# A change to a kernel

A Trainium2 kernel in Tile. Each change is traced through the code before it is run; then its result is given, and at the end why.

## The inputs

From the reference program:

~~~python
D_MODEL = 1024
BATCH = 1
SEQ = 512
DEPTH = 2
MEM_TOKENS = 256
N_BRANCH = 4
BRANCH_DIM = 512
CONV_DIM = 512
CONV_WIDTH = 3
DSA_HEADS = 8
DSA_HEAD_DIM = 64
IDX_HEADS = 8
IDX_DIM = 64
TOPK_MAX = 256
Q_BLOCK = 128
HG_HEADS = 4
HG_DK = 128
HG_DV = 128
HG_CHUNK = 64
MEM_HEADS = 4
MEM_HEAD_DIM = 128
ROPE_THETA = 500000.0
ROT_DIM = DSA_HEAD_DIM // 4
FFN_DIM = ((8 * D_MODEL // 3 + 255) // 256) * 256
EPS = 1e-6
SPLIT_SIZES = (CONV_DIM, CONV_DIM, CONV_DIM,
               DSA_HEADS * DSA_HEAD_DIM, DSA_HEAD_DIM, DSA_HEAD_DIM,
               IDX_HEADS * IDX_DIM, IDX_DIM, IDX_HEADS,
               HG_HEADS * HG_DK, HG_HEADS * HG_DK, HG_HEADS * HG_DV, HG_HEADS * HG_DV,
               MEM_HEADS * MEM_HEAD_DIM,
               N_BRANCH * D_MODEL)
IN_COLS = sum(SPLIT_SIZES)
kernel_name = 'hybrid_gated_conv_dsa_hgrn2_mem'
_drawn_inputs = setup_inputs
def setup_inputs(seed: int = 0) -> dict:
    key = jax.random.key(seed)
    ks = jax.random.split(key, 20)
    f32 = jnp.float32
    def nrm(k, shape, scale):
        return jax.random.normal(k, shape, f32) * scale
    def gain(k, shape):
        return 1.0 + 0.02 * jax.random.normal(k, shape, f32)
    return {
        'x': nrm(ks[0], (BATCH, SEQ, D_MODEL), 1.0),
        'mem': nrm(ks[1], (BATCH, MEM_TOKENS, D_MODEL), 1.0),
        'positions': jnp.broadcast_to(jnp.arange(SEQ, dtype=jnp.int32), (BATCH, SEQ)),
        'norm_mix': gain(ks[2], (DEPTH, D_MODEL)),
        'w_in': nrm(ks[3], (DEPTH, D_MODEL, IN_COLS), D_MODEL ** -0.5),
        'conv_w': nrm(ks[4], (DEPTH, CONV_WIDTH, CONV_DIM), CONV_WIDTH ** -0.5),
        'dsa_q_norm': gain(ks[5], (DEPTH, DSA_HEAD_DIM)),
        'dsa_k_norm': gain(ks[6], (DEPTH, DSA_HEAD_DIM)),
        'hgrn_lower_bounds': nrm(ks[7], (DEPTH, HG_HEADS * HG_DK), 0.5),
        'hgrn_out_norm': gain(ks[8], (DEPTH, HG_DV)),
        'mem_norm': gain(ks[9], (D_MODEL,)),
        'mem_w_kv': nrm(ks[10], (DEPTH, D_MODEL, 2 * MEM_HEADS * MEM_HEAD_DIM), D_MODEL ** -0.5),
        'mem_q_norm': gain(ks[11], (DEPTH, MEM_HEAD_DIM)),
        'mem_k_norm': gain(ks[12], (DEPTH, MEM_HEAD_DIM)),
        'w_lift': nrm(ks[13], (DEPTH, N_BRANCH, BRANCH_DIM, D_MODEL), BRANCH_DIM ** -0.5),
        'w_out': nrm(ks[14], (DEPTH, D_MODEL, D_MODEL), D_MODEL ** -0.5),
        'norm_ffn': gain(ks[15], (DEPTH, D_MODEL)),
        'ffn_w_up': nrm(ks[16], (DEPTH, D_MODEL, 2 * FFN_DIM), D_MODEL ** -0.5),
        'ffn_w_down': nrm(ks[17], (DEPTH, FFN_DIM, D_MODEL), FFN_DIM ** -0.5),
    }
def setup_inputs(seed=0):
    import zlib
    import numpy as np
    out = dict(_drawn_inputs(seed))
    spreads = {}
    factors = {'dsa_q_norm': 8.0,
     'dsa_k_norm': 8.0,
     'hgrn_lower_bounds': 4.192,
     'hgrn_out_norm': 5.98,
     'mem_norm': 8.0,
     'mem_q_norm': 8.0,
     'mem_k_norm': 8.0,
     'norm_ffn': 2.704}
    for name, (base, spread) in spreads.items():
        noise = np.random.default_rng([zlib.crc32(name.encode()), seed]).standard_normal(out[name].shape)
        drawn = base * np.exp(spread * noise) if base else spread * noise
        out[name] = __import__('jax').numpy.asarray(drawn.astype(out[name].dtype))
    for name, factor in factors.items():
        out[name] = (out[name] * factor).astype(out[name].dtype)
    return out
~~~

## The kernel

This version passes the check below. Parts that the changes do not touch are left out, as marked.

~~~python
import math
from contextlib import ExitStack
from itertools import chain
import numpy as np
import concourse.bass as bass
import concourse.tile as tile
from concourse import mybir
from concourse.masks import make_identity
from concourse._compat import with_exitstack
F32 = mybir.dt.float32
F32R = mybir.dt.float32r
I32 = mybir.dt.int32
U8 = mybir.dt.uint8
AF = mybir.ActivationFunctionType
OP = mybir.AluOpType
AX = mybir.AxisListType
PSUM = bass.MemoryType.PSUM
P = 128
S = 512
NT = S // P
D = 1024
KD = D // P
DEPTH = 2
MEM = 256
HD = 64
ROT = 16
# ... lines 27 to 31 left out
ROPE_THETA = 500000.0
C_AX, C_AB, C_AC, C_DQ, C_DK, C_IQ, C_IK = 0, 512, 1024, 1536, 2048, 2176, 2688
C_GQ, C_GF, C_GI, C_GG, C_MQ, C_GATE = 2760, 3272, 3784, 4296, 4808, 5320
REPL = -3.0e38
NONC = -2.0e38
OFF = -1.0e30
AHEAD = 3000
EARLY = ["mmbcmmbmmbsccsmmcsssmsccbmb", "mmbmmbmmcbsccsmmcsssmsccbmb"]
MM_BUFS = 3
TR_BUFS = 3
# ... lines 42 to 48 stand in the diff
SPACER = 48
R1, R2 = 6, 3
def pieces(value, bits, count):
    out, rest = [], value
    for _ in range(count):
        e = math.floor(math.log2(rest))
        q = 2.0 ** (e - bits + 1)
        c = math.floor(rest / q) * q
        out.append(c)
        rest -= c
    return out + [float(np.float32(rest))]
@with_exitstack
def hybrid_trunk(ctx: ExitStack, tc: tile.TileContext, x, mem, positions, norm_mix, w_in, conv_w,
                 dsa_q_norm, dsa_k_norm, hgrn_lower_bounds, hgrn_out_norm, mem_norm, mem_w_kv,
                 mem_q_norm, mem_k_norm, w_lift, w_out, norm_ffn, ffn_w_up, ffn_w_down, out):
    nc = tc.nc
    act, dve, pe, pool = nc.scalar, nc.vector, nc.tensor, nc.gpsimd
    consts = ctx.enter_context(tc.tile_pool(name="consts", bufs=1))
    start = ctx.enter_context(ExitStack())
    state = ctx.enter_context(tc.tile_pool(name="state", bufs=1))
    wpool = ctx.enter_context(tc.tile_pool(name="weights", bufs=2))
    psx = ctx.enter_context(ExitStack())
    bank = {}
    def mixer_banks():
# ... lines 73 to 75 left out
        bank.update(mm=lambda: pm.tile([P, 512], F32, name="mm"),
                    at=lambda: pa.tile([P, 512], F32, name="at", bufs=AT_BUFS),
                    tr=lambda: pa.tile([P, 512], F32, name="tr", bufs=TR_BUFS))
    def ffn_banks():
# ... lines 80 to 82 left out
        turn = [0]
        def down():
            turn[0] ^= 1
            return pc.tile([P, 512], F32, name="AB"[turn[0]])
# ... lines 87 to 89 left out
    sp = start.enter_context(tc.tile_pool(name="start", bufs=1))
# ... lines 91 to 94 left out
    def A(dst, src, func, **kw):
        names = tables.get(func, ())
        name = table["set"] if table["set"] in names else next(iter(names), None)
        if name is not None and name != table["set"]:
            load = act.preload_act_table_set(name)
            for u in table["users"]:
                tc.add_manual_dep(load.ins, u.name, order, reason="table set")
            table.update(set=name, load=load.ins, users=[])
        i = act.activation(dst, src, func, **kw)
        if name is not None:
            tc.add_manual_dep(i.ins, table["load"].name, order, reason="table set")
            table["users"].append(i.ins)
        return i
    def mm_ps():
        return bank["mm"]()
    def at_ps():
        return bank["at"]()
    def tr_ps():
        return bank["tr"]()
    def f(ap):
        return ap.bitcast(F32)
    consts.tile([P, SPACER], F32, name="spacer")
    ident = consts.tile([P, P], F32, name="ident")
    make_identity(nc, ident)
    ones_d = consts.tile([P, P], F32, name="ones_d")
    dve.memset(ones_d, 1.0 / D)
    ones_h = consts.tile([P, P], F32, name="ones_h")
    dve.memset(ones_h, 1.0 / P)
    eps = consts.tile([P, 1], F32, name="eps")
    dve.memset(eps, EPS)
    half = consts.tile([P, 1], F32, name="half")
    dve.memset(half, -math.log(2.0))
    one = consts.tile([P, 1], F32, name="one")
    dve.memset(one, 1.0)
    neg = consts.tile([P, P], F32, name="neg")
    dve.memset(neg, NONC)
    causal_bias = consts.tile([P, P], F32, name="causal_bias")
    dve.memset(causal_bias, 0.0)
    pool.affine_select(causal_bias, causal_bias, pattern=[[-1, P]], compare_op=OP.is_ge, fill=OFF,
                       base=0, channel_multiplier=1)
    future = consts.tile([P, P], U8, name="future")
    dve.tensor_scalar(future, causal_bias, 0.0, None, op0=OP.is_lt)
    tri_f = sp.tile([P, P], F32, name="tri_f")
    dve.memset(tri_f, 1.0)
    pool.affine_select(tri_f, tri_f, pattern=[[1, P]], compare_op=OP.is_ge, fill=0.0, base=0,
                       channel_multiplier=-1)
    tri = consts.tile([P, P], U8, name="tri")
    dve.tensor_copy(tri, tri_f)
# ... lines 143 to 169 stand in the diff
    def g_mix(l, c):
        return prm[:, l * KD + c:l * KD + c + 1]
# ... lines 172 to 180 stand in the diff
    gq_b, gk_b = [], []
    for l in range(DEPTH):
        a = sp.tile([P, HD], F32, name=f"gq_raw{l}")
        nc.gpsimd.dma_start(a, bass.AP(tensor=dsa_q_norm.tensor, offset=dsa_q_norm.offset + l * HD,
                                       ap=[[0, P], [1, HD]]))
        g = consts.tile([P, HD], F32, name=f"gq{l}")
        dve.tensor_scalar(g, a, HD ** -0.5, None, op0=OP.mult)
        gq_b.append(g)
        b = consts.tile([P, HD], F32, name=f"gk{l}")
# ... lines 190 to 192 left out
    def rstd(dst, ms, y, a):
        A(y, ms, AF.Ln, bias=eps[:, 0:1])
        A(y, y, AF.Exp, scale=-0.5, bias=half[:, 0:1])
        A(a, y, AF.Square, scale=2.0)
        dve.scalar_tensor_tensor(a, ms, EPS, a, op0=OP.add, op1=OP.mult)
        dve.scalar_tensor_tensor(dst, a, 3.0, y, op0=OP.subtract, op1=OP.mult, reverse0=True)
    def rstd_into(dst, ms, scratch, n):
        rstd(dst, ms, scratch(n), scratch(n))
    def small(n, name="small", bufs=12):
        return consts.tile([P, 8], F32, name=name, bufs=bufs)[:, :n]
    def sigmoid(dst, z, e):
        A(e, z, AF.Abs)
        A(e, e, AF.Exp, scale=-1.0)
        A(e, e, AF.Ln, bias=one[:, 0:1])
        dve.scalar_tensor_tensor(e, z, 0.0, e, op0=OP.min, op1=OP.subtract)
        A(dst, e, AF.Exp)
    class Chunk:
# ... lines 210 to 217 stand in the diff
                e = min(kt, k + self.step)
                m = (e - k) * n
                hi, lo = (wpool.tile([P, 1024], F32R, name=nm, bufs=W_BUFS)[:, :m].rearrange("p (k n) -> p k n", n=n)
                          for nm in ("w_hi", "w_lo"))
                with tc.high_priority(offset=AHEAD):
                    behind(A(hi, raw[:, k:e], AF.Copy), "mt" if "w" in first else "mt3" if k else "prm")
                    dve.tensor_sub(lo, raw[:, k:e], f(hi))
                self.parts.append((range(k, e), hi, lo))
            first["w"] = True
        def at(self, k):
            hi, lo = self.parts[k // self.step][1:]
            return hi[:, k % self.step, :], lo[:, k % self.step, :]
        def tile(self, k, j):
            hi, lo = self.at(k)
            return hi[:, j * P:(j + 1) * P], lo[:, j * P:(j + 1) * P]
    def wchunk(src, kt, n):
        return Chunk(src, kt, n)
    def pair(a, k, s=slice(None)):
        return a[0][:, k, s], a[1][:, k, s]
    def features(w, a, js, k0=0, kt=None, pss=None):
        kt = w.kt if kt is None else kt
        pss = [mm_ps() for _ in js] if pss is None else pss
        for ks, _, _ in w.parts:
            for j, ps in zip(js, pss):
                for k in ks:
                    mm3(ps, w.tile(k, j), pair(a, k0 + k), k0 + k == 0, k0 + k == kt - 1)
        return pss
    def tokens(w, a, t, ps, k0=0, kt=None):
        kt = w.kt if kt is None else kt
        for k in range(k0, k0 + w.kt):
            mm3(ps, pair(a, k, slice(t * P, (t + 1) * P)), w.at(k - k0), k == 0, k == kt - 1)
    def mm3(ps, a, b, first, last, go_on=False):
        ah, al = a
        bh, bl = b
        pe.matmul(ps, ah, bh, start=first, stop=False, skip_group_check=go_on)
        pe.matmul(ps, ah, bl, start=False, stop=False, skip_group_check=go_on)
        pe.matmul(ps, al, bh, start=False, stop=last, skip_group_check=go_on)
    x_dram = nc.dram_tensor("x_spill", [P, KD, S], F32, kind="Internal").ap()
    kv_dram = [nc.dram_tensor(f"kv{l}", [P, 4, 2, 2, MEM], F32, kind="Internal").ap() for l in range(DEPTH)]
    def new_h():
        return (state.tile([P, KD, S], F32R, name="h_hi", bufs=1),
                state.tile([P, KD, S], F32R, name="h_lo", bufs=1))
    def h_chunk(h, ssq, c, gain, xs):
        A(h[0][:, c, :], xs, AF.Copy, scale=gain)
        dve.scalar_tensor_tensor(h[1][:, c, :], xs, gain, f(h[0][:, c, :]), op0=OP.mult, op1=OP.subtract)
# ... lines 263 to 275 left out
    def norm_feature(ssq):
        ps = tr_ps()
        pe.matmul(ps, ones_d, ssq, start=True, stop=True)
# ... lines 279 to 281 left out
    def norm_token(ssq):
        ps = tr_ps()
        for t in range(NT):
            pe.matmul(ps[:, t:t + 1], ssq[:, t * P:(t + 1) * P], ones_d[:, 0:1], start=True, stop=True)
# ... lines 286 to 288 left out
    def steps(*gens):
        gens = list(gens)
        while gens:
            for g in list(gens):
                if next(g, gens) is gens:
                    gens.remove(g)
    cos2 = consts.tile([P, NT, ROT], F32, name="cos2")
    sin2 = consts.tile([P, NT, ROT], F32, name="sin2")
    pos_i = sp.tile([NT, P], I32, name="pos_i")
    nc.gpsimd.dma_start(pos_i, positions.rearrange("b (c p) -> (b c) p", p=P))
    def rope_tables():
        rp = sp
        pos_f = rp.tile([NT, P], F32, name="pos_f")
        dve.tensor_copy(pos_f, pos_i)
        ps = tr_ps()
        pe.transpose(ps[:, :NT], pos_f, ident[:NT, :NT])
# ... lines 305 to 309 left out
        for j in range(ROT // 2):
            dve.tensor_scalar(r[:, :, j], pos, float(freq[j]), None, op0=OP.mult)
# ... lines 312 to 314 left out
        def nearest(dst, src, scale):
            dve.tensor_scalar(dst, src, scale, None, op0=OP.mult)
            dve.tensor_scalar(dst, dst, 1.5 * 2.0 ** 23, None, op0=OP.add)
            dve.tensor_scalar(dst, dst, -1.5 * 2.0 ** 23, None, op0=OP.add)
        n, q, qa, y2, sn, cs, t1 = (tt(f"rope{i}") for i in range(7))
        for period, bits, count in ((2 * math.pi * 4096, 7, 5), (math.pi / 2, 9, 3)):
            nearest(n, r, 1.0 / period)
            for c in pieces(period, bits, count):
                dve.scalar_tensor_tensor(r, n, -c, r, op0=OP.mult, op1=OP.add)
        nearest(q, n, 0.25)
        dve.scalar_tensor_tensor(q, q, -4.0, n, op0=OP.mult, op1=OP.add)
        dve.scalar_tensor_tensor(qa, q, -1.0, q, op0=OP.mult, op1=OP.max)
        dve.tensor_mul(y2, r, r)
        for dst, top in ((sn, 9), (cs, 10)):
            dve.tensor_scalar(dst, y2, -1.0 / (top * (top - 1)), 1.0, op0=OP.mult, op1=OP.add)
            for k in range(top - 2, 1, -2):
                dve.tensor_mul(dst, dst, y2)
                dve.tensor_scalar(dst, dst, -1.0 / (k * (k - 1)), 1.0, op0=OP.mult, op1=OP.add)
        dve.tensor_mul(sn, sn, r)
        dve.tensor_scalar(n, qa, -1.0, 2.0, op0=OP.mult, op1=OP.add)
        dve.tensor_mul(q, q, n)
        dve.tensor_scalar(qa, qa, -1.0, 1.0, op0=OP.mult, op1=OP.add)
        for d, u, v, op in ((sin2, sn, cs, OP.add), (cos2, cs, sn, OP.subtract)):
            dve.tensor_mul(y2, u, qa)
            dve.tensor_mul(t1, v, q)
            dve.tensor_tensor(y2, y2, t1, op=op)
            for hf in range(2):
                dve.tensor_copy(d[:, :, hf * 8:hf * 8 + 8], y2.rearrange("p (a b) -> p a b", b=ROT // 2))
    h = new_h()
    mem_ss = small(2, name="mem_ss", bufs=1)
    mem_r = small(2, name="mem_r", bufs=1)
    mem_sq = sp.tile([P, D], F32, name="mem_sq")
    mt = (sp.tile([P, KD, MEM], F32R, name="mt_hi"), sp.tile([P, KD, MEM], F32R, name="mt_lo"))
    mem_r2, mem_r8 = small(8, name="mem_r2", bufs=1), small(8, name="mem_r8", bufs=1)
    def mem_in_T():
# ... lines 350 to 364 stand in the diff
        dve.tensor_copy(mem_r8.rearrange("p (a b) -> p a b", b=4), mem_r[:, :, None].to_broadcast([P, 2, 4]))
# ... lines 366 to 375 stand in the diff
        for t in range(NT):
            behind(A(mem_sq, xin[:, t, :], AF.Square, scale=D ** -0.5, accum_out=xs[:, t:t + 1]), "mt")
        rstd_into(r_t, xs, small, NT)
        ps = tr_ps()
        for t in range(NT):
            diag = sp.tile([P, P], F32, name="diag", bufs=2)
            dve.tensor_scalar(diag, ident, r_t[:, t:t + 1], float(P), op0=OP.mult, op1=OP.mult)
            pe.matmul(ps[:, t * P:(t + 1) * P], ones_h, diag, start=True, stop=True)
        A(r_b, ps, AF.Copy)
        norms.extend((r_t, r_b))
        xc = sp.tile([P, KD, S], F32, name="xc")
        for c in range(KD):
            ps = tr_ps()
            for t in range(NT):
                pe.transpose(ps[:, t * P:(t + 1) * P], xin[:, t, c * P:(c + 1) * P], ident)
            A(xc[:, c, :], ps, AF.Copy)
            h_chunk(h, None, c, g_mix(0, c), xc[:, c, :])
            if c % 2:
                nc.scalar.dma_start(x_dram[:, c - 1:c + 1, :], xc[:, c - 1:c + 1, :])
                yield
    def mem_kv(l):
        kv = sp.tile([P, 4, 2, 2, MEM], F32R, name="kv", bufs=1)
        for half in range(2):
            pss = [mm_ps() for _ in range(2)]
            for k0 in (0, 4):
                w = wchunk(mem_w_kv[l][k0 * P:(k0 + 4) * P, half * 512:(half + 1) * 512], 4, 512)
                for ks, _, _ in w.parts:
                    for t in range(2):
                        for k in ks:
                            mm3(pss[t], pair(mt, k0 + k, slice(t * P, (t + 1) * P)), w.at(k),
                                k0 + k == 0, k0 + k == KD - 1)
                if k0 == 0:
                    yield
            if half:
                for t in range(2):
                    ps = pss[t].rearrange("p (h d) -> p h d", d=P)
                    hi, lo = (kv[:, :, 1, e, t * P:(t + 1) * P] for e in range(2))
                    with tc.high_priority(offset=AHEAD):
                        A(hi, ps, AF.Copy, scale=mem_r[:, t:t + 1])
                        dve.scalar_tensor_tensor(lo, ps, mem_r[:, t:t + 1], f(hi), op0=OP.mult, op1=OP.subtract)
            else:
                kus = [sp.tile([P, 4, P], F32, name="ku", bufs=2) for _ in range(2)]
                ms, r = small(8), small(8, "mk_r", 2)
                for t, ku in enumerate(kus):
                    with tc.high_priority(offset=AHEAD):
                        A(ku.rearrange("p a b -> p (a b)"), pss[t], AF.Copy)
                for t, ku in enumerate(kus):
                    sq = scratch512(S).rearrange("p (a b) -> p a b", b=P)
                    A(sq, ku, AF.Square, scale=P ** -0.5)
                    dve.tensor_reduce(ms[:, 4 * t:4 * t + 4], sq, axis=AX.X, op=OP.add)
                dve.tensor_mul(ms, ms, mem_r2)
                rstd_into(r, ms, small, 8)
                dve.tensor_mul(r, r, mem_r8)
                for t, ku in enumerate(kus):
                    dve.tensor_mul(ku, ku, r[:, 4 * t:4 * t + 4, None].to_broadcast([P, 4, P]))
                for q in range(2):
                    ps = tr_ps()
                    for j in range(2):
                        for t in range(2):
# ... lines 435 to 454 stand in the diff
    dve.tensor_sub(e1, a1, mx)
    A(e0, e0, AF.Exp)
    A(e1, e1, AF.Exp)
    dve.tensor_add(sm, e0, e1)
    dve.reciprocal(sm, sm)
    dve.tensor_mul(e0, e0, sm)
    dve.tensor_mul(e1, e1, sm)
    dve.tensor_add(e1, e0, e1)
    dve.tensor_sub(e1, e1, e0)
    dve.tensor_scalar(mx, e1, 2.0 ** -60, None, op0=OP.max)
    A(mx, mx, AF.Ln)
    dve.tensor_scalar(z0, e1, 0.0, OFF, op0=OP.is_le, op1=OP.mult)
    dve.tensor_add(llb, mx, z0)
    dve.tensor_scalar(nllb, llb, -1.0, None, op0=OP.mult)
    dve.tensor_scalar(inv, e1, -1.0, 1.0, op0=OP.mult, op1=OP.add)
    dve.tensor_scalar(inv, inv, 2.0 ** -60, None, op0=OP.max)
    dve.reciprocal(inv, inv)
    def mixer(l, h, norms, cm, cf):
# ... lines 473 to 475 left out
        dve.tensor_scalar(r8_t, r_t, 8 ** -0.5, None, op0=OP.mult)
# ... lines 477 to 482 left out
        def lift(n, y, merged, last=None):
            def gates(m):
                gw = wchunk(w_in[l][:, C_GATE + n * D + m * P:C_GATE + n * D + (m + 2) * P], KD, 256)
                gs = [gate_tile()[:, :S] for _ in range(2)]
                for g, ps in zip(gs, features(gw, h, (0, 1))):
# ... lines 488 to 491 left out
                    else:
                        A(g, g, AF.Tanh, scale=0.5)
# ... lines 494 to 496 left out
            for m in range(0, KD, 2):
                if look:
                    gs, ahead = ahead, gates(m + 2) if m + 2 < KD else None
# ... lines 500 to 503 left out
                for i in range(2):
                    g, pl = gs[i], pls[i]
                    with tc.high_priority(offset=AHEAD):
                        dst = merged[:, m + i, :] if n == 3 else g
                        if n == 1:
                            dve.scalar_tensor_tensor(dst, g, 2.0, pl, op0=OP.mult, op1=OP.mult)
                        else:
                            dve.scalar_tensor_tensor(dst, g, 1.0, pl, op0=OP.add, op1=OP.mult)
# ... lines 512 to 515 left out
                yield
        def pool_(name, side="right"):
            return tc.tile_pool(name=name, bufs=1, side=side, reuse_waits="tile")
# ... lines 519 to 524 left out
        def script(steps, gens):
            for c in steps:
                next(gens[c], None)
            for name, g in gens.items():
                if name != "s":
                    for _ in g:
                        pass
        def weave(main, back, ratio):
            for _ in main:
                for _ in range(ratio):
                    next(back, None)
            for _ in back:
                pass
        def conv_branch(y):
            for c2 in range(2):
                us = [gate_tile(), gate_tile()]
                w = wchunk(w_in[l][:, C_AX + c2 * 256:C_AX + (c2 + 1) * 256], KD, 256)
# ... lines 542 to 545 left out
                yield
                w = wchunk(w_in[l][:, C_AC + c2 * 256:C_AC + (c2 + 1) * 256], KD, 256)
                for j, ps in enumerate(features(w, h, (0, 1))):
# ... lines 549 to 553 left out
                    A(v, u[:, 0:S], AF.Copy, scale=g_conv(l, 0, c))
                    dve.scalar_tensor_tensor(v, u[:, 1:S + 1], g_conv(l, 1, c), v, op0=OP.mult, op1=OP.add)
                    dve.scalar_tensor_tensor(u[:, 2:], u[:, 2:], g_conv(l, 2, c), v, op0=OP.mult, op1=OP.add)
                    dve.tensor_mul(u[:, 2:], u[:, 2:], r_b)
                yield
                w = wchunk(w_in[l][:, C_AB + c2 * 256:C_AB + (c2 + 1) * 256], KD, 256)
                for j, ps in enumerate(features(w, h, (0, 1))):
# ... lines 561 to 563 left out
                    A(y[0][:, c, :], u, AF.Copy)
                    dve.tensor_sub(y[1][:, c, :], u, f(y[0][:, c, :]))
                yield
        def mem_branch(mp, y_m):
            r2 = small(NT, "r2", 1)
            dve.tensor_mul(r2, r_t, r_t)
            for q in range(2):
                w = wchunk(w_in[l][:, C_MQ + q * 256:C_MQ + (q + 1) * 256], KD, 256)
                kvs = []
                for j in range(2):
                    k = mp.tile([P, 2, MEM], F32R, name="mk", bufs=2)
                    nc.sync.dma_start(f(k), kv_dram[l][:, 2 * q + j, 0])
                    kvs.append(k)
                qgs, rss = [], []
                for j, pq in enumerate(features(w, h, (0, 1))):
                    qh = mp.tile([P, S], F32R, name="qg_hi", bufs=2)
# ... lines 580 to 588 stand in the diff
                    ms, rs = small(NT), small(NT, "mrs", 3)
                    dve.tensor_mul(ms, pm[:, :NT], r2)
                    rstd_into(rs, ms, small, NT)
                    dve.scalar_tensor_tensor(rs, rs, P ** -0.5, r_t, op0=OP.mult, op1=OP.mult)
                    qgs.append((qh, ql))
                    rss.append(rs)
                yield
                for j in range(2):
                    hh, rs, k = 2 * q + j, rss[j], kvs[j]
                    v = mp.tile([P, 2, MEM], F32R, name="mv", bufs=MV_BUFS)
                    nc.sync.dma_start(f(v), kv_dram[l][:, hh, 1])
                    for hf in range(2):
                        ps = at_ps()
                        for i in range(2):
                            s = slice((2 * hf + i) * P, (2 * hf + i + 1) * P)
# ... lines 604 to 608 left out
                        dve.tensor_mul(mx, mx, rs[:, 2 * hf:2 * hf + 2])
                        prs = []
                        for i in range(2):
                            p = mp.tile([P, MEM], F32, name="mprob", bufs=MP_BUFS)
                            A(p, ps[:, i * MEM:(i + 1) * MEM], AF.Exp, bias=mx[:, i:i + 1],
                              scale=rs[:, 2 * hf + i:2 * hf + i + 1], accum_out=sm[:, i:i + 1])
# ... lines 615 to 617 left out
                        for i, p in enumerate(prs):
                            dve.tensor_scalar(p, p, sm[:, i:i + 1], None, op0=OP.mult)
                            for b in range(2):
                                pe.transpose(pp[:, (2 * b + i) * P:(2 * b + i + 1) * P], p[:, b * P:(b + 1) * P], ident)
                        ph, pl = (mp.tile([P, 2, 2 * P], F32R, name=nm, bufs=1) for nm in ("mpt_hi", "mpt_lo"))
                        pp = pp.rearrange("p (a b) -> p a b", b=2 * P)
                        A(ph, pp, AF.Copy)
                        dve.tensor_sub(pl, pp, f(ph))
                        py = at_ps()[:, :2 * P]
# ... lines 627 to 629 left out
                        d = slice(hf * 2 * P, (hf + 1) * 2 * P)
                        A(y_m[0][:, hh, d], py, AF.Copy)
                        dve.tensor_sub(y_m[1][:, hh, d], py, f(y_m[0][:, hh, d]))
                        yield
        def values(hv):
            for q in range(2):
                w = wchunk(w_in[l][:, C_GI + q * 256:C_GI + (q + 1) * 256], KD, 256)
                for t in range(NT):
                    ps = mm_ps()[:, :256]
                    tokens(w, h, t, ps)
                    A(hv[:, t, q * 256:(q + 1) * 256], ps, AF.Copy, scale=r_t[:, t:t + 1])
                yield
        with pool_("dsa") as dp:
# ... lines 643 to 651 left out
            def attend(t, dp2, y_b):
                n = (t + 1) * P
                s = slice(t * P, (t + 1) * P)
                for q in range(2):
                    probs = []
                    for i in range(4):
                        ps = at_ps()[:, :n]
# ... lines 659 to 661 left out
                        dve.tensor_tensor_reduce(out=p, in0=ps, in1=biases[t], scale=-1.0, scalar=-OFF * 4,
                                                 op0=OP.add, op1=OP.min, accum_out=mx)
                        A(p, p, AF.Exp, bias=mx, scale=-1.0, accum_out=sm)
                        dve.reciprocal(sm, sm)
                        A(p, p, AF.Copy, scale=sm)
                        probs.append(p)
                    pt = dp2.tile([P, NT, S], F32, name="pt", bufs=PT_BUFS)
                    for b in range(t + 1):
                        pp = tr_ps()
                        for e in range(2):
                            for i in range(2):
                                pe.transpose(pp[:, (2 * e + i) * P:(2 * e + i + 1) * P],
                                             probs[2 * i + e][:, b * P:(b + 1) * P], ident)
                        A(pt[:, b, :], pp, AF.Copy)
# ... lines 676 to 681 left out
                    hi, lo = (y_b[x][:, 2 * q:2 * q + 2, s] for x in range(2))
                    A(hi, pv, AF.Copy)
                    dve.tensor_sub(lo, pv, f(hi))
                    yield
            with pool_("idx") as ip:
# ... lines 687 to 690 left out
                def rope(u, heads, t):
# ... lines 692 to 698 left out
                    hf = ROT // 2
                    dve.tensor_sub(v[:, :, 0:hf], a[:, :, 0:hf], b[:, :, hf:])
                    dve.tensor_add(v[:, :, hf:], a[:, :, hf:], b[:, :, 0:hf])
                def headnorm(u, heads, gain):
                    sq = ip.tile([P, 4, HD], F32, name="hn_sq", bufs=1)[:, :heads]
                    A(sq, u, AF.Square, scale=HD ** -0.5)
# ... lines 705 to 710 left out
                def heads_T(dst, h0, u, heads, t):
                    ps = tr_ps()[:, :heads * HD]
                    for i in range(heads // 2):
                        pe.transpose(ps[:, i * P:(i + 1) * P], u[:, i * P:(i + 1) * P], ident)
                    ps = ps.rearrange("p (a b) -> p a b", b=P)
                    s = slice(t * P, (t + 1) * P)
                    for e in range(2):
                        d = dst[:, h0 + e:h0 + heads:2, s]
                        src = ps[e * HD:(e + 1) * HD]
                        A(d[0:HD], src, AF.Copy)
                        dve.tensor_sub(d[HD:P], src, f(d[0:HD]))
                def unit(ps, t, c0, heads):
                    u = ip.tile([P, 4, HD], F32, name="unit", bufs=3)[:, :heads]
                    A(u.rearrange("p a b -> p (a b)"), ps[:, c0:c0 + heads * HD], AF.Copy, scale=r_t[:, t:t + 1])
                    return u
                def twin(ps, t, c0, norm, dst):
                    u = ip.tile([P, 2, HD], F32, name="twin", bufs=2)
                    A(u[:, 0, :], ps[:, c0:c0 + HD], AF.Copy, scale=r_t[:, t:t + 1])
# ... lines 729 to 733 left out
                    pe.transpose(ps, u.rearrange("p a b -> p (a b)"), ident)
                    s = slice(t * P, (t + 1) * P)
                    A(dst[0][:, s], ps, AF.Copy)
                    dve.tensor_sub(dst[1][0:HD, s], ps[0:HD], f(dst[0][0:HD, s]))
# ... lines 738 to 741 left out
                def c_kv(ps, t):
                    A(vt[:, t, :], ps[:, 64:128], AF.Copy, scale=r_t[:, t:t + 1])
# ... lines 744 to 747 left out
                def c_last(ps, t):
                    A(iw[:, t, :], ps[:, 192:200], AF.Copy, scale=r8_t[:, t:t + 1])
# ... lines 750 to 758 left out
                def select(t):
                    n = (t + 1) * P
                    score = ip.tile([P, S], F32, name="score", bufs=1)[:, :n]
                    for hh in range(8):
                        ps = at_ps()[:, :n]
                        dots(ps, iqS, ikS, hh, t, n)
                        rel = ip.tile([P, S], F32, name="rel", bufs=2)[:, :n]
                        A(rel, ps, AF.Relu, scale=HD ** -0.5)
                        if hh == 0:
                            dve.tensor_scalar(score, rel, iw[:, t, 0:1], 0.0, op0=OP.mult, op1=OP.add)
                        else:
                            dve.scalar_tensor_tensor(score, rel, iw[:, t, hh:hh + 1], score, op0=OP.mult,
                                                     op1=OP.add)
                    dve.copy_predicated(score[:, t * P:], future, neg)
                    yield
                    for i in range(TOPK // 8):
# ... lines 775 to 777 left out
                        if i % 4 == 3:
                            yield
                    dve.tensor_scalar(biases[t], score, REPL, OFF, op0=OP.not_equal, op1=OP.mult)
                def projections():
                    for c0, n, handle in ((C_DK, 256, c_kv), (C_DK + 256, 256, c_iq), (C_DK + 512, 200, c_last),
                                          (C_DQ, 256, c_q(0)), (C_DQ + 256, 256, c_q(1))):
                        w = wchunk(w_in[l][:, c0:c0 + n], KD, n)
# ... lines 785 to 788 left out
                        yield
                y_m, y_a = new_y(mix2), new_y(mix)
                with pool_("memat", "left") as mp:
                    sel = chain(select(1), select(2), select(3))
                    script(EARLY[l], {"b": projections(), "c": conv_branch(y_a), "m": mem_branch(mp, y_m), "s": sel})
                mgp = cf.enter_context(pool_("mgp", "left"))
                merged = mgp.tile([P, KD, S], F32, name="merged")
# ... lines 796 to 799 left out
            with pool_("att", "left") as dp2:
                weave(chain(lift(0, y_a, merged), values(hv)), chain(*(attend(t, dp2, y_b) for t in range(NT))), R2)
        with pool_("hgrn") as hp:
# ... lines 803 to 817 left out
            def logits():
                for q in range(2):
                    for nm, base in (("zf", C_GF), ("zq", C_GQ), ("zg", C_GG)):
                        w = wchunk(w_in[l][:, base + q * 256:base + (q + 1) * 256], KD, 256)
# ... lines 822 to 825 left out
                        yield
            def head(hh):
                z, zq, zg = (zs[nm, hh] for nm in ("zf", "zq", "zg"))
                e, ls = tmp("e"), tmp("ls")
                A(e, z, AF.Abs)
                A(e, e, AF.Exp, scale=-1.0)
# ... lines 832 to 834 left out
                else:
                    A(e, e, AF.Ln, scale=inv[:, c], bias=inv[:, c])
                dve.scalar_tensor_tensor(ls, z, 0.0, e, op0=OP.min, op1=OP.subtract)
                dve.tensor_sub(z, ls, z)
                if l:
                    A(e, ls, AF.Abs, bias=nllb[:, c])
                    A(e, e, AF.Exp, scale=-1.0)
# ... lines 842 to 844 left out
                dve.tensor_tensor_scan(cum, chunk_mult, ls, 0.0, op0=OP.mult, op1=OP.add)
# ... lines 846 to 875 left out
                yield
                pa = at_ps()
# ... lines 878 to 886 left out
                for t in range(NT - 1):
                    pe.transpose(pk[:, t * P:(t + 1) * P], ks[:, t * P:(t + 1) * P], ident)
                kst = hp.tile([P, NT - 1, P], F32, name="kst")
                A(kst, pk[:, :(NT - 1) * P].rearrange("p (a b) -> p a b", b=P), AF.Copy)
# ... lines 891 to 895 left out
                for t in range(NT - 1):
                    u = pu[:, t * P:(t + 1) * P]
                    if t == 0:
                        A(st[:, 0, :], u, AF.Copy)
                    else:
                        dve.scalar_tensor_tensor(st[:, t, :], st[:, t - 1, :], dl[:, t:t + 1], u,
                                                 op0=OP.mult, op1=OP.add)
                po = at_ps()
                for t in range(NT):
                    s = slice(t * P, (t + 1) * P)
                    pe.matmul(po[:, s], hv[:, t, hh * P:(hh + 1) * P], am[:, t, :], start=True, stop=t == 0)
                    if t:
# ... lines 908 to 914 stand in the diff
                pe.matmul(pm, ones_h, osq, start=True, stop=True)
                y, a = tmp("ls"), tmp("ks")
                dve.tensor_mul(zg, zg, po)
                rstd(y, pm, y, a)
                dve.tensor_mul(y, y, zg)
                A(y_c[0][:, hh, :], y, AF.Copy)
                dve.tensor_sub(y_c[1][:, hh, :], y, f(y_c[0][:, hh, :]))
                yield
            script(HG[l], {"z": logits(), "H": chain(*(head(hh) for hh in range(4))), "l": lift(1, y_b, merged)})
# ... lines 924 to 927 left out
        sx = (res.tile([P, KD // 2, 768], F32R, name="s_hi"), res.tile([P, KD // 2, 768], F32R, name="s_lo"))
        if last_layer:
            xr = res.tile([P, NT, D], F32, name="x_tok")
        else:
            xr = res.tile([P, KD, S], F32, name="xT")
            for c in range(KD):
                nc.sync.dma_start(xr[:, c, :], x_dram[:, c, :])
        with pool_("outp") as op:
            mg = (op.tile([P, KD, S], F32R, name="mg_hi"), op.tile([P, KD, S], F32R, name="mg_lo"))
# ... lines 937 to 944 left out
            def last(m):
                A(mg[0][:, m, :], merged[:, m, :], AF.Copy, scale=0.5)
                dve.scalar_tensor_tensor(mg[1][:, m, :], merged[:, m, :], 0.5, f(mg[0][:, m, :]),
                                         op0=OP.mult, op1=OP.subtract)
# ... lines 949 to 951 left out
            def forms(m):
                square(ssq2, m, x_at(m))
                if last_layer:
                    ps = tr_ps()
                    for t in range(NT):
                        pe.transpose(ps[:, t * P:(t + 1) * P], x_at(m)[:, t * P:(t + 1) * P], ident)
                    A(xr[:, :, m * P:(m + 1) * P], ps.rearrange("p (a b) -> p a b", b=P), AF.Copy)
# ... lines 959 to 961 left out
                u, v, w, z = (gate_tile()[:, :S] for _ in range(4))
                z = z[:, :S // 2]
                a, b = slice(0, S // 2), slice(S // 2, S)
                A(u, x_at(c), AF.Copy, scale=g_ffn(l, c))
                A(v, x_at(m), AF.Copy, scale=g_ffn(l, m))
                dve.tensor_sub(w[:, a], u[:, a], u[:, b])
                dve.tensor_sub(u[:, b], v[:, b], u[:, b])
                dve.scalar_tensor_tensor(w[:, b], u[:, a], -1.0, u[:, b], op0=OP.mult, op1=OP.subtract)
                dve.scalar_tensor_tensor(z, w[:, b], -1.0, v[:, a], op0=OP.mult, op1=OP.subtract)
                for dst, n, src in ((h2, slice(c, c + 1), u), (h2, slice(m, m + 1), v)):
                    A(dst[0][:, n, :], src[:, None, :], AF.Copy)
                    dve.tensor_sub(dst[1][:, n, :], src[:, None, :], f(dst[0][:, n, :]))
                for s, src in ((slice(0, S), w), (slice(S, S + S // 2), z)):
                    A(sx[0][:, k, s], src, AF.Copy)
                    dve.tensor_sub(sx[1][:, k, s], src, f(sx[0][:, k, s]))
            residual(x_at, w_out[l], mg, KD, 256, None, None, None, done=forms)
        return h2, sx, ssq2, xr, merged
    def residual(x_at, w2d, a, kt, cols, h2, ssq2, gain, spill=False, done=None):
        for m0 in range(0, KD, cols // P):
# ... lines 981 to 983 left out
            while k0 < kt:
                n = min(per, kt - k0)
                ws.append((k0, n, wchunk(w2d[k0 * P:(k0 + n) * P, m0 * P:m0 * P + cols], n, cols)))
                k0 += n
            pss = [mm_ps() for _ in range(cols // P)]
            for js in ([range(cols // P)] if m0 + cols // P < KD else [[j] for j in range(cols // P)]):
                for k0, n, w in ws:
                    features(w, a, js, k0, kt, [pss[j] for j in js])
# ... lines 992 to 1001 left out
    def down_tokens(x_tok, w2d, a, kt, store):
        for c0 in range(0, D, 512):
            cols = slice(c0, c0 + 512)
            pss = [mm_ps() for _ in range(NT)]
            for k0 in range(0, kt, 4):
                n = min(4, kt - k0)
                w = wchunk(w2d[k0 * P:(k0 + n) * P, cols], n, 512)
                for ks, _, _ in w.parts:
                    for t in range(NT):
                        for k in ks:
                            mm3(pss[t], pair(a, k0 + k, slice(t * P, (t + 1) * P)), w.at(k),
                                k0 + k == 0, k0 + k == kt - 1)
# ... lines 1014 to 1017 left out
    class Block:
# ... lines 1019 to 1021 left out
        def rows(self, src, odd, i):
            return src.rearrange("(k e p) n -> p k e n", e=2, p=P)[:, 2 * i:2 * i + 2, odd, :]
        def load(self, src, odd):
            for i in range(2):
                nc.sync.dma_start(self.raw[:, 2 * i:2 * i + 2, :], self.rows(src, odd, i))
            return self
        def add(self, src, odd):
            for i in range(2):
                nc.gpsimd.dma_start(self.raw[:, 2 * i:2 * i + 2, :], self.rows(src, odd, i), accum_op=OP.add)
# ... lines 1031 to 1036 left out
        def split(self):
            parts = []
            for i in range(2):
                hi, lo = (wpool.tile([P, 1024], F32R, name=nm, bufs=W_BUFS)[:, :2 * self.n].rearrange("p (k n) -> p k n", n=self.n)
                          for nm in ("w_hi", "w_lo"))
                with tc.high_priority(offset=AHEAD):
                    A(hi, self.raw[:, 2 * i:2 * i + 2, :], AF.Copy)
                    dve.tensor_sub(lo, self.raw[:, 2 * i:2 * i + 2, :], f(hi))
                parts.append((hi, lo))
            return parts
    def ffn(l, h, sx, ssq, xr, spare):
# ... lines 1048 to 1055 left out
        with tc.tile_pool(name="ffn", bufs=1) as fp:
# ... lines 1057 to 1068 left out
            def product(pss, form, parts, first, mid=None):
                src, odd, s0 = form
                n = parts[0][0].shape[2]
                for i, (hi, lo) in enumerate(parts):
                    for t in range(2):
                        for k in range(2):
                            kk = 2 * i + k
                            c = kk if odd is None else 2 * kk + odd
                            mm3(pss[t][:, :n], pair(src, c, slice(s0 + t * P, s0 + (t + 1) * P)),
                                (hi[:, k, :], lo[:, k, :]), first and kk == 0, kk == 3, not first)
                    if i == 0 and mid is not None:
                        mid()
            def turn(tiles, t0, q):
                n = widths[q]
                base = 4 * (q % 3)
                for t, src in enumerate(tiles):
                    ps = tr_ps()
                    for i in range(n // P):
                        pe.transpose(ps[:, i * P:(i + 1) * P], src[:, i * P:(i + 1) * P], ident)
                    ps = ps[:, :n].rearrange("p (a b) -> p a b", b=P)
                    hi, lo = (x[:, base:base + n // P, (t0 + t) * P:(t0 + t + 1) * P] for x in a)
                    A(hi, ps, AF.Copy)
                    dve.tensor_sub(lo, ps, f(hi))
            def tmps(i, n):
                return [spare[:, 2 * i + t, :n] for t in range(2)]
            def accs(name):
                return [bank[name]() for _ in range(2)]
# ... lines 1096 to 1130 left out
            def silu_mul(dst, src, t, other):
                A(dst, src, AF.Silu, scale=norm["r"][:, t:t + 1])
                dve.scalar_tensor_tensor(dst, other, norm["n"][:, t:t + 1], dst, op0=OP.mult, op1=OP.mult)
            pending = []
            def flush():
                for args in pending:
                    turn(*args)
# ... lines 1138 to 1140 left out
            def down(q):
                g0, g1 = ends[q]
                f0, f1 = g0 * 512, min(g1 * 512, FF)
                kt = (f1 - f0) // P
# ... lines 1145 to 1197 left out
    for l in range(DEPTH):
        with ExitStack() as ctx_ffn:
            with ExitStack() as ctx_mix:
                hf, sx, ssq, xr, spare = mixer(l, h, (lambda: (norm_token(ssq), norm_feature(ssq))) if l else (lambda: norms),
# ... lines 1202 to 1222 left out
    for i, (shape, dtype) in enumerate(_OUTS):
# ... lines 1224 to 1230 left out
~~~

## The check

Each version is built for the chip and then run in the instruction-level simulator with its race detector on. The run must end, and the outputs must be finite and agree with the reference within bounds. A version can fail by a data race, a semaphore race, a deadlock, NaN or inf, wrong values, a read of memory that it has not written, or a refusal by the build. The simulator fills memory that was never written with NaN and refuses most reads of bytes that still belong to an earlier tile. Tile gives a tile its slot at its first write; tiles of one tag take their slots in the order in which the code first writes them, while other ready work may be reordered; a deadlock over slots is found when the kernel is built. The race detector takes semaphore waits and drains, with what follows from them, as order. Queue order serves between TensorE's matmuls and transposes, except in the row-tile case below; on another engine it does not order a compute instruction's write after an earlier compute instruction's read, whatever the distance. It also counts as data races, when nothing orders them, two engines on one PSUM bank and 32-partition quadrant, reads included; two matmuls from different row tiles of one tiling mode into one bank and quadrant; and two Pool instructions in which different Q7 cores both read or both write the same 16 partitions, the cores being counted from each operand's start partition. A wait on an engine's compute instruction covers its earlier compute instructions. Most reads of SBUF or PSUM bytes last written under another tensor's name are refused, padding included.

## Change 1, to the kernel above

~~~diff
--- before.py
+++ after.py
@@ -42,7 +42,7 @@
 AT_BUFS = 2
 HB = 2
 HG = ["zzzHHlHlHzzzHHHHll", "zzzHHHHllzzzHHHllH"]
-WARM = 14
+WARM, FILL = 9, 5
 LOOK = ["0000", "0010"]
 W_BUFS, RAW_BUFS, G_BUFS, PT_BUFS, PR_BUFS = 3, 2, 4, 2, 5
 MV_BUFS, MP_BUFS = 1, 3
@@ -143,27 +143,29 @@
     ps = tr_ps()
     for _ in range(WARM):
         pe.matmul(ps[:, :P], ones_d, ones_d, start=True, stop=True)
+    rows_m = sp.tile([KD, P], F32, name="rows_m")
     rows = sp.tile([P, P], F32, name="rows")
-    n_rows = 78
+    n_rows = 70
     warm = consts.tile([P, 1], F32, name="warm")
     A(warm, one, AF.Exp)
     mem_in = sp.tile([P, 2, D], F32, name="mem_in")
     for hf in range(2):
         cs = slice(hf * D // 2, (hf + 1) * D // 2)
         nc.sync.dma_start(mem_in[:, :, cs], mem[0][:, cs].rearrange("(t p) d -> p t d", p=P))
+    nc.scalar.dma_start(rows_m, mem_norm.rearrange("(c p) -> c p", p=P))
     for lo, src in ((0, norm_mix.rearrange("l (c p) -> (l c) p", p=P)),
                     (16, norm_ffn.rearrange("l (c p) -> (l c) p", p=P)),
-                    (32, mem_norm.rearrange("(c p) -> c p", p=P)),
-                    (40, conv_w.rearrange("l w (c p) -> (l w c) p", p=P)),
-                    (64, hgrn_lower_bounds.rearrange("l (c p) -> (l c) p", p=P)),
-                    (72, hgrn_out_norm), (74, mem_q_norm), (76, mem_k_norm)):
-        (nc.scalar if lo < 64 else nc.gpsimd).dma_start(rows[lo:lo + src.shape[0], :], src)
+                    (32, conv_w.rearrange("l w (c p) -> (l w c) p", p=P)),
+                    (56, hgrn_lower_bounds.rearrange("l (c p) -> (l c) p", p=P)),
+                    (64, hgrn_out_norm), (66, mem_q_norm), (68, mem_k_norm)):
+        (nc.scalar if lo < 56 else nc.gpsimd).dma_start(rows[lo:lo + src.shape[0], :], src)
+    prm_m = consts.tile([P, KD], F32, name="prm_m")
     prm = consts.tile([P, n_rows], F32, name="prm")
     first = {}
-    def parameters():
+    def parameters(dst, src, n):
         ps = at_ps()
-        pe.transpose(ps[:, :n_rows], rows[:n_rows, :], ident[:n_rows, :n_rows])
-        first["prm"] = A(prm, ps[:, :n_rows], AF.Copy)
+        pe.transpose(ps[:, :n], src[:n, :], ident[:n, :n])
+        return A(dst, ps[:, :n], AF.Copy)
     def behind(i, *names):
         for n in names:
             tc.add_manual_dep(i.ins, first[n].ins.name, order, reason="first work")
@@ -172,9 +174,9 @@
     def g_ffn(l, c):
         return prm[:, 16 + l * KD + c:16 + l * KD + c + 1]
     def g_mem(c):
-        return prm[:, 32 + c:33 + c]
+        return prm_m[:, c:c + 1]
     def g_conv(l, w, c):
-        i = 40 + (l * 3 + w) * 4 + c
+        i = 32 + (l * 3 + w) * 4 + c
         return prm[:, i:i + 1]
     def col(i):
         return prm[:, i:i + 1]
@@ -210,8 +212,10 @@
         def __init__(self, src, kt, n):
             self.kt, self.step = kt, min(kt, 1024 // n)
             raw = wpool.tile([P, 2048], F32, name="w_raw", bufs=RAW_BUFS)[:, :kt * n].rearrange("p (k n) -> p k n", n=n)
-            for k in ((0, kt // 2) if "w" not in first else (0,)):
-                e = kt if "w" in first else k + kt // 2
+            halves = first.get("n", 0) < 2
+            first["n"] = first.get("n", 0) + 1
+            for k in ((0, kt // 2) if halves else (0,)):
+                e = k + kt // 2 if halves else kt
                 nc.sync.dma_start(raw[:, k:e], src[k * P:e * P].rearrange("(k p) n -> p k n", p=P))
             self.parts = []
             for k in range(0, kt, self.step):
@@ -350,15 +354,17 @@
         def turned(c):
             ps = tr_ps()
             for t in range(2):
-                pe.transpose(ps[:, t * P:(t + 1) * P], mem_in[:, t, c * P:(c + 1) * P], ident)
+                first["turn"] = pe.transpose(ps[:, t * P:(t + 1) * P], mem_in[:, t, c * P:(c + 1) * P], ident)
             return ps
-        early = [turned(c) for c in range(TR_BUFS)]
-        parameters()
+        first["prm"] = parameters(prm_m, rows_m, KD)
         for c in range(KD):
-            ps = early[c] if c < TR_BUFS else turned(c)
+            ps = turned(c)
             first["mt" if c > 3 else "mt3"] = A(mt[0][:, c, :], ps[:, :MEM], AF.Copy, scale=g_mem(c))
             dve.scalar_tensor_tensor(mt[1][:, c, :], ps[:, :MEM], g_mem(c), f(mt[0][:, c, :]),
                                      op0=OP.mult, op1=OP.subtract)
+        ps = at_ps()
+        for _ in range(FILL):
+            behind(pe.matmul(ps[:, :P], ones_d, ones_d, start=True, stop=True), "turn")
         for t in range(2):
             A(mem_sq, mem_in[:, t, :], AF.Square, scale=D ** -0.5, accum_out=mem_ss[:, t:t + 1])
         rstd_into(mem_r, mem_ss, small, 2)
@@ -366,10 +372,15 @@
         dve.tensor_mul(mem_r2, mem_r8, mem_r8)
     norms = []
     def first_h():
+        parameters(prm, rows, n_rows)
+        yield
+        yield
         xin = sp.tile([P, NT, D], F32, name="xin")
         for hf in range(2):
             nc.sync.dma_start(xin[:, 2 * hf:2 * hf + 2, :],
                               x[0, hf * 2 * P:(hf + 1) * 2 * P, :].rearrange("(t p) d -> p t d", p=P))
+            if hf == 0:
+                yield
         xs = small(NT, "xs", 1)
         r_t = small(NT, "rstd_t", 2)
         r_b = state.tile([P, S], F32, name="rstd", bufs=1)
@@ -435,20 +446,19 @@
                             pe.transpose(ps[:, (2 * j + t) * P:(2 * j + t + 1) * P], kus[t][:, 2 * q + j, :], ident)
                     ps = ps.rearrange("p (a b) -> p a b", b=MEM)
                     hi, lo = (kv[:, 2 * q:2 * q + 2, 0, e, :] for e in range(2))
-                    A(hi, ps, AF.Copy, scale=col(76 + l))
-                    dve.scalar_tensor_tensor(lo, ps, col(76 + l), f(hi), op0=OP.mult, op1=OP.subtract)
+                    A(hi, ps, AF.Copy, scale=col(68 + l))
+                    dve.scalar_tensor_tensor(lo, ps, col(68 + l), f(hi), op0=OP.mult, op1=OP.subtract)
             nc.scalar.dma_start(kv_dram[l][:, :, half], f(kv[:, :, half]))
             yield
     mem_in_T()
-    steps(mem_kv(0), first_h())
+    steps(chain(mem_kv(0), mem_kv(1)), first_h())
     rope_tables()
-    steps(mem_kv(1))
     start.close()
     H4 = 4
     llb = consts.tile([P, H4], F32, name="llb")
     nllb = consts.tile([P, H4], F32, name="nllb")
     inv = consts.tile([P, H4], F32, name="inv")
-    a0, a1 = prm[:, 64:68], prm[:, 68:72]
+    a0, a1 = prm[:, 56:60], prm[:, 60:64]
     mx, e0, e1, sm, z0 = (small(H4, name=f"lb{i}", bufs=1) for i in range(5))
     dve.tensor_max(mx, a0, a1)
     dve.tensor_sub(e0, a0, mx)
@@ -580,9 +590,9 @@
                     ql = mp.tile([P, S], F32R, name="qg_lo", bufs=2)
                     sq = scratch512(S)
                     with tc.high_priority(offset=AHEAD):
-                        A(qh, pq, AF.Copy, scale=col(74 + l))
+                        A(qh, pq, AF.Copy, scale=col(66 + l))
                         A(sq, pq, AF.Square)
-                        dve.scalar_tensor_tensor(ql, pq, col(74 + l), f(qh), op0=OP.mult, op1=OP.subtract)
+                        dve.scalar_tensor_tensor(ql, pq, col(66 + l), f(qh), op0=OP.mult, op1=OP.subtract)
                     pm = tr_ps()
                     for t in range(NT):
                         pe.matmul(pm[:, t:t + 1], sq[:, t * P:(t + 1) * P], ones_h[:, 0:1], start=True, stop=True)
@@ -908,7 +918,7 @@
                         pe.matmul(po[:, s], st[:, t - 1, :], cum[:, s], start=False, stop=True)
                 sg_ = tmp("d")
                 sigmoid(sg_, zg, sg_)
-                dve.scalar_tensor_tensor(zg, zg, col(72 + l), sg_, op0=OP.mult, op1=OP.mult)
+                dve.scalar_tensor_tensor(zg, zg, col(64 + l), sg_, op0=OP.mult, op1=OP.mult)
                 osq = tmp("e")
                 A(osq, po, AF.Square)
                 pm = tr_ps()
~~~

### Trace

1. The hunks in order.
   - `WARM, FILL = 9, 5`: fewer warm-up matmuls, and a new count.
   - Parameters: new `rows_m` [8,128] in `sp` and `prm_m` [128,8] in consts. `rows` is repacked to 70 rows. `parameters(dst, src, n)` takes arguments and returns its copy.
   - `g_mem` reads `prm_m`; `g_conv` starts at 32.
   - `Chunk`: the split loads depend on `first["n"]`, so they cover two chunks.
   - `mem_in_T`: no `early` list, parameters first, and FILL matmuls into an `at` bank held behind "turn".
   - `first_h`: calls `parameters(prm, ...)` and gains three yields.
   - `mem_kv`: `col(68 + l)`. The driver becomes `steps(chain(mem_kv(0), mem_kv(1)), first_h())`.
   - Later indices: `a0, a1`, `col(66 + l)`, `col(64 + l)`.

2. Row packing. norm_mix has 2*8 = 16 rows, 0..15. norm_ffn takes 16..31. conv_w has 2*3*4 = 24 rows, 32..55. The lower bounds have 2*4 = 8 rows, 56..63. The three norms have two rows each: 64..65, 66..67 and 68..69. The total is 70 = `n_rows`, so `rows[:70]` has no unwritten row when the transpose reads it.
   Readers: `g_conv(1,2,3)` gives 32+5*4+3 = 55, the last conv row. `a0` = 56:60 and `a1` = 60:64 are the two layers of bounds. `col(64+l)` is hgrn_out_norm, `col(66+l)` mem_q_norm and `col(68+l)` mem_k_norm. `g_ffn` at 16 and `g_mix` at 0 have not moved. Every printed reader agrees with the new layout.

3. The new small transpose. `rows_m` is written by `nc.scalar.dma_start(rows_m, mem_norm.rearrange("(c p) -> c p", p=P))`, 1024 = 8 x 128, which fills the tile. `pe.transpose(ps[:, :8], rows_m[:8, :], ident[:8, :8])` gives [128, 8] fp32 in one bank. ScalarE copies it to `prm_m`, all 8 columns. `g_mem(c)` for c = 0, 3, 7 reads columns 0, 3, 7, a [128,1] fp32 pointer scalar. Every operand is legal, and each byte is written before its read under its own name.

4. Space. consts: `prm` goes from 312 to 280 bytes and `prm_m` adds 32, so growth is nil. `sp` gains 512 bytes for `rows_m`. The total cannot be formed from the printed lines; the growth is small.

5. Is `prm` read before it is written, now that `first_h` fills it? `steps` gives each generator one turn per round.
   - Round 1: `mem_kv(0)` runs the k0=0 chunk and its matmuls and yields, reading no `prm`. `first_h` then runs `parameters(prm, rows, n_rows)` and yields.
   - Round 2: `mem_kv(0)` runs k0=4, the norm, and `A(hi, ps, AF.Copy, scale=col(68 + l))`. The writing copy is already traced, so Tile sees a plain read-after-write.
   - Later: `first_h` reads `g_mix(0, c)` in round 4, and the bounds are read after `steps`. All come after the write, so the question closes on the round order.

6. Does `first_h` finish, and does the chain? `mem_kv` yields four times, after k0=0 and at the end, for each half. The chain yields eight times, `mem_kv(1)` starting in round 5.
   `first_h` goes: round 1 `parameters`, round 2 nothing, round 3 the first `xin` load, round 4 the second load, squares, `r_b`, and c = 0, 1. Rounds 5 to 7 do c = 2..7, and it ends in round 8. `steps` drops ended generators, so `norms`, `h`, `x_dram`, `kv_dram[0]` and `kv_dram[1]` are all filled before `start.close()`. `rope_tables()` moves behind `mem_kv(1)`, but its `sp` pool is still open there and its printed reads do not involve `kv`.

7. `behind` keys. `first["prm"]` is set in `mem_in_T` before any Chunk. "mt3" is last set at c=3 and "mt" at c=7. The first Chunk has kt=4, n=512, step 2: k=0 goes behind "prm" and k=2 behind "mt3". The later ones go behind "mt", `first["w"]` being set. All targets precede their users in code, so no cycle is formed. `first["n"]` is an integer, but no `behind` call names "n".
   Chunk loads: for chunk 0 the loop gives k=0, e=2 and k=2, e=4; chunk 1 is the same. Chunk 2 has `halves` false, giving k=0, e=4. Each covers all of `raw[:, 0:4]`.

8. FILL. `behind(pe.matmul(ps[:, :P], ones_d, ones_d, ...), "turn")`: "turn" is the last transpose, c=7, t=1, on TensorE and earlier in code. The operands are both `ones_d` [128,128] fp32, and the output is 128 columns of one bank. It relies on `pe.transpose` returning an instruction with `.ins`. The builder's definition is not printed; transpose is a form of MATMUL, and the printed use of `pe.matmul` is the same kind of call. This remains a small residual risk.

9. Slots of `at` (AT_BUFS = 2) during the start: tile 1 is `parameters(prm_m)`, released by its ACT copy. Tile 2 is FILL, with no reader, released after five matmuls. Tile 3 is `parameters(prm)`, which waits for tile 1's copy. That copy waits only on the `rows_m` load. FILL waits for transposes, which need `tr` slots released by the `mt` copies, and these need `prm_m`. The chain runs one way.
   Slots of `tr` (3): eight `turned` tiles, each released by its ACT and VectorE readers before the third next is needed. `early` held three banks until `prm` was ready; that hold is gone.

10. Interleaving `mem_kv(1)` with `first_h`. `mm` (3 slots) is used only by `mem_kv`, two tiles per half. Those two stay open over the yield after k0=0, while `first_h` uses only `tr` and, once, `at`. No tile of `tr`, `ku` or `small` is held over a yield in either generator: `ms`, `r`, `kus` and each `ps` finish inside one turn. `kv` has one slot: layer 1's first write must wait for both layer 0 `kv_dram` stores, which depend on nothing later. `mk_r` has two, one per layer. No cycle of slots appears.

11. PSUM hazards: ACT and VectorE both read a turned bank, and TensorE rewrites slots. Tile orders same-tile accesses and slot reuse. The new accesses all go through pool tiles, so those orders cover them. `start=True` on FILL clears bits only in its own bank; the Trainium skill's PSUM page says that the zero region is the 2 KiB bank of the output, and no open group lives in that bank. The K=8 transpose and the full-array matmuls both start at row 0, and write different `at` slots.

12. `mem_sq` is written by `mem_in_T` squares and by `first_h` squares, both on ACT and of one tile, tracked by Tile. Moving `xin` loads later changes only timing.

13. Weighing. No fault was met. The riskiest new access is the `col(68 + l)` read in `mem_kv(0)`, whose writer moved to another generator. It is closed by `parameters(prm, rows, n_rows)` standing before `first_h`'s first yield, one round earlier. The remaining doubts are the unprinted return value of `pe.transpose` and any unprinted `prm` index. The forecast is a pass.

Verdict before the run: it passes the check (chance of passing: 90 in 100).

### Result

The version passed the check.

## Why change 1 passed

A near version read memory that it had not written, or went out of bounds:

~~~text
RuntimeError: Attempt to read data for sbuf tensor prm_130 (id: 22) accessed memory that's uninitialized
~~~

From that version to this one:

~~~diff
--- before.py
+++ after.py
@@ -373,6 +373,6 @@
     norms = []
     def first_h():
+        parameters(prm, rows, n_rows)
         yield
-        parameters(prm, rows, n_rows)
         yield
         xin = sp.tile([P, NT, D], F32, name="xin")
@@ -380,4 +380,6 @@
             nc.sync.dma_start(xin[:, 2 * hf:2 * hf + 2, :],
                               x[0, hf * 2 * P:(hf + 1) * 2 * P, :].rearrange("(t p) d -> p t d", p=P))
+            if hf == 0:
+                yield
         xs = small(NT, "xs", 1)
         r_t = small(NT, "rstd_t", 2)
@@ -393,5 +395,4 @@
         A(r_b, ps, AF.Copy)
         norms.extend((r_t, r_b))
-        yield
         xc = sp.tile([P, KD, S], F32, name="xc")
         for c in range(KD):
~~~

The place most likely to break is `prm`. Its writer moved from `mem_in_T` into the generator `first_h`, while `mem_kv(0)` reads it through `scale=col(68 + l)`. `steps` calls `next` on the chain first in every round. In round 1 `mem_kv(0)` stops at `if k0 == 0: yield` and has read no `prm`; `first_h` then runs `parameters(prm, rows, n_rows)` before its first yield. In round 2 `mem_kv(0)` reaches the `col(68 + l)` copies, so the write is already traced and Tile records a read after a write.

The near version has that call one yield later. In its round 2 the readers are traced before `first_h` takes its second turn, so no earlier write exists for them to wait on. The message names `prm_130` as read uninitialized, which matches. It does not name the instruction; the first reader is likely `A(hi, ps, AF.Copy, scale=col(68 + l))` or the VectorE line after it. The split of the `xin` loads and the dropped yield leave seven yields in both versions and do not touch `prm`.

The rule comes from the code and the message: Tile takes dependencies from traced order, and a read traced before the only write sees unwritten bytes.

On a chip. No chip run of this version is shown, and a pass in the simulator leaves that open.

The trace in hindsight. The forecast was right. Step 5 decided it: it ran `steps` by rounds and placed the `prm` write in round 1 and the first reads in round 2, exactly what the near version breaks. Step 13 named the same access.

Step 9 has one false line: "That copy waits only on the `rows_m` load". The copy waits for the transpose, which also reads `ident[:n, :n]`, so for `make_identity` too; the absence of a cycle stands.

Step 8 rested on a guess about what `pe.transpose` returns, and step 13 left unprinted `prm` indices open; the pass settles both for the simulator. Step 4 left the space total unformed; the build accepted it.

To carry over. When a constant's writer is moved into a generator that is interleaved with its readers, count the turns of the driver and check that the write is traced in an earlier turn than the first read.
